# A change to a kernel

A Trainium2 kernel in Tile. Each change is traced through the code before it is run; then its result is given, and at the end why.

## The inputs

From the reference program:

~~~python
D_MODEL = 1024
BATCH = 1
SEQ = 256
DEPTH = 2
HEAD_DIM = 64
N_HEADS_TOTAL = D_MODEL // HEAD_DIM
N_HEADS_A = N_HEADS_TOTAL // 4
N_HEADS_B = N_HEADS_TOTAL // 4
N_HEADS_C = N_HEADS_TOTAL // 2
N_KV_C = N_HEADS_C // 4
N_IDX_HEADS = 4
IDX_DIM = HEAD_DIM
TOPK_MAX = 256
WINDOW = 128
BLOCK = 128
ROPE_THETA = 10000.0
NORM_EPS = 1e-6
MIX_WIDTH = N_HEADS_TOTAL * HEAD_DIM
D_FF = -(-8 * D_MODEL // (3 * 256)) * 256
_COLS = (N_HEADS_A * HEAD_DIM, HEAD_DIM, HEAD_DIM,
         N_IDX_HEADS * IDX_DIM, IDX_DIM, N_IDX_HEADS,
         N_HEADS_B * HEAD_DIM, N_HEADS_B * HEAD_DIM, N_HEADS_B * HEAD_DIM,
         N_HEADS_C * HEAD_DIM, N_KV_C * HEAD_DIM, N_KV_C * HEAD_DIM)
IN_COLS = sum(_COLS)
CTX_LEN = 256
GRID_W = 64
EPS = 1e-6
A_HEADS = 4
A_QK = 128
A_V = 256
A_WIDTH = A_HEADS * A_V
A_CHUNK = 64
F_BIAS_LO = 3.0
F_BIAS_HI = 6.0
B_HEADS = 8
B_QK = 64
B_V = 128
B_WIDTH = B_HEADS * B_V
B_QBLOCK = 128
ROPE_AXIS_DIM = B_QK // 2
C_GROUPS = 4
N_BRANCH = 3
def setup_inputs(seed=0):
    out = dict(first_inputs(seed))
    for name, value in second_inputs(seed + 1).items():
        if name != "x":
            out[name + "_2"] = value
    return out
def setup_inputs(seed=0):
    import zlib
    import numpy as np
    out = dict(_drawn_inputs(seed))
    spreads = {}
    factors = {'ln1': 3.11,
     'ln2': 6.24,
     'qn_a': 8.0,
     'kn_a': 8.0,
     'qn_c': 8.0,
     'kn_c': 8.0,
     'sinks': 8.0,
     'g_out': 5.735,
     'norm_w_2': 8.0,
     'b_ada_2': 3.649,
     'a_norm_w_2': 8.0,
     'q_norm_w_2': 8.0,
     'k_norm_w_2': 8.0,
     'lambda_q1_2': 8.0,
     'lambda_k1_2': 8.0,
     'lambda_q2_2': 6.339,
     'lambda_k2_2': 8.0,
     'subln_w_2': 8.0}
    for name, (base, spread) in spreads.items():
        noise = np.random.default_rng([zlib.crc32(name.encode()), seed]).standard_normal(out[name].shape)
        drawn = base * np.exp(spread * noise) if base else spread * noise
        out[name] = jnp.asarray(drawn.astype(out[name].dtype))
    for name, factor in factors.items():
        out[name] = (out[name] * factor).astype(out[name].dtype)
    return out
~~~

## The kernel

This version passes the check below. Parts that the changes do not touch are left out, as marked.

~~~python
import math
from contextlib import ExitStack
import concourse.bass as bass
import concourse.tile as tile
from concourse import mybir
F32 = mybir.dt.float32
F32R = mybir.dt.float32r
I32 = mybir.dt.int32
AF = mybir.ActivationFunctionType
ALU = mybir.AluOpType
AX = mybir.AxisListType
PSUM = bass.MemoryType.PSUM
# ... lines 13 to 15 left out
L = 256
T2 = 2 * L
DEPTH = 2
KC = D // 128
WB = 256
D_FF = 2816
FC = D_FF // 128
EPS = 1e-6
QA, KA, VA, QI, KI, WI, QB, VB = 0, 256, 320, 384, 640, 704, 708, 1220
# ... lines 25 to 43 left out
class Pipe:
# ... lines 45 to 49 left out
    def add(self, gen, after=(), group=None, limit=0):
        it = Pipe.Item(gen, list(after), group, limit)
        self.waiting.append(it)
        return it
    def advance(self, it):
        try:
            it.due = self.t + (next(it.gen) or 1)
        except StopIteration:
            it.done = True
            self.live.remove(it)
    def step(self, starts=1, only=None):
        self.t += 1
        for it in list(self.live):
            if it.due <= self.t and (only is None or it in only):
                self.advance(it)
        for it in list(self.waiting):
            if starts >= 1 and (only is None or it in only) and all(a.done for a in it.after) and (
                    it.group is None or sum(i.group == it.group for i in self.live) < it.limit):
                starts -= 1
                self.waiting.remove(it)
                self.live.append(it)
                self.advance(it)
        return starts
    def needed(self, items):
        todo, out = list(items), []
        while todo:
            it = todo.pop()
            if it.done or it in out:
                continue
            out.append(it)
            todo += it.after
            if it.group is not None:
                todo += [i for i in self.live if i.group == it.group]
        return out
class Norm:
    pass
class Program:
    def __init__(self, tc, stack, args, out, order=None, upto=None):
        self.tc, self.nc, self.a, self.out, self.stack, self.upto = tc, tc.nc, args, out, stack, upto
        self.dry = order is None
        self.order = [] if self.dry else order
        self.pipe = Pipe()
        self.rate, self.acc = 1, 0.0
        self.pending = []
        self.nd = self.ns = self.nt = 0
        self.half = 0
        self.blk = {}
        self.consumed = set()
        self.split_done = set()
    def pool(self, name, side="left"):
        return self.tc.tile_pool(name=name, bufs=1, side=side, reuse_waits="tile")
    def ps(self, tag):
        return self.psum.tile([128, 512], F32, name="ps_" + tag, tag="ps_" + tag, bufs=self.banks[tag])
    def load_const(self, name, pool):
        src = self.a[name]
        t = pool.tile(list(src.shape), F32, name=name)
        self.nc.scalar.dma_start(t, src)
        return t
    def fetch(self, j):
        kind, kch, pieces = self.order[j]
        bufs = self.wbufs[0]
        i = j - bufs
        if i >= 0 and i not in (self.consumed if self.order[i][0] == "g" else self.split_done):
# ... lines 113 to 115 left out
        v = t[:, :kch * n].rearrange("p (k c) -> p k c", k=kch)
        o = 0
        for name, l, r, c, w in pieces:
            src = self.a[name][l][r:r + 128 * kch, c:c + w]
            self.nc.sync.dma_start(v[:, :, o:o + w], src.rearrange("(k p) c -> p k c", p=128))
# ... lines 121 to 123 left out
    def split_half(self, force=False):
        while self.ns < self.nd and self.order[self.ns][0] == "g":
# ... lines 126 to 129 left out
        w = [i for i in range(j) if self.order[i][0] == "w"]
# ... lines 131 to 133 left out
        kch = self.order[j][1]
        n = sum(p[4] for p in self.order[j][2])
        if self.half == 0:
            for i, nm in ((1, "whi"), (2, "wlo")):
                t = self.wp.tile([128, KC * WB], F32R, name=nm, tag=nm, bufs=self.wbufs[1])
                self.blk[j][i] = t[:, :kch * n].rearrange("p (k c) -> p k c", k=kch)
        k0, k1 = ((0, (kch + 1) // 2), ((kch + 1) // 2, kch))[self.half]
        hi, lo = self.blk[j][1], self.blk[j][2]
        if k1 > k0:
            self.nc.scalar.copy(hi[:, k0:k1], raw[:, k0:k1])
            self.nc.vector.tensor_tensor(lo[:, k0:k1], raw[:, k0:k1], hi[:, k0:k1].bitcast(F32), op=ALU.subtract)
# ... lines 145 to 150 left out
    def ahead(self):
        if self.dry:
            return
        while self.nd < len(self.order) and self.fetch(self.nd):
            self.nd += 1
    def take(self, pieces, kch=KC):
        spec = ("w", kch, tuple(pieces))
        if self.dry:
            self.order.append(spec)
            return Nothing(), Nothing()
        j = self.nt
        assert self.order[j] == spec, (self.order[j], spec)
        self.ahead()
        while j not in self.split_done:
            assert self.split_half(), j
            self.ahead()
        self.nt += 1
        self.cur = j
        return self.blk[j][1], self.blk[j][2]
    def drop(self, back=0):
        if not self.dry:
            w = [i for i in range(self.nt) if self.order[i][0] == "w"]
            self.consumed.add(w[-1 - back])
            self.ahead()
    def take_g(self, name, l, r, c, n):
        spec = ("g", 1, ((name, l, r, c, n),))
        if self.dry:
            self.order.append(spec)
            return Nothing()
        j = self.nt
        assert self.order[j] == spec, (self.order[j], spec)
        self.ahead()
        assert self.nd > j
        self.nt += 1
        self.consumed.add(j)
        return self.blk[j][0][:, 0]
    def tick(self):
        if not self.dry:
            self.split_half()
            self.ahead()
        self.acc = min(self.acc, 0.9) + self.rate
        self.acc = self.pipe.step(self.acc)
    def drain(self, items=None, starts=4, fill=0):
        n = 0
        while True:
            need = self.pipe.needed(items if items is not None else self.pipe.live + self.pipe.waiting)
            if not need:
                return
            self.pipe.step(starts, need)
            if not self.dry:
                self.split_half()
                self.ahead()
            n += 1
            if fill and n % fill == 0:
                self.fill()
    def split(self, src, hi, lo, act=True):
        if act:
            self.nc.scalar.copy(hi, src)
# ... lines 209 to 226 stand in the diff
                 KC)
        self.tick()
    def transposes(self, ps, blocks):
        for o, src in blocks:
            self.nc.tensor.transpose(ps[:, o:o + 128], src, self.ident)
    def rsqrt(self, v, y, t, e=None):
        e = e or self.nc.vector
        e.tensor_scalar(y.bitcast(I32), v.bitcast(I32), -0.5, float(0x5F3759DF), op0=ALU.mult, op1=ALU.add)
        for _ in range(3):
            if e is self.nc.vector:
                e.scalar_tensor_tensor(t, y, -0.5, y, op0=ALU.mult, op1=ALU.mult)
                e.tensor_tensor(t, t, v, op=ALU.mult)
                e.scalar_tensor_tensor(y, t, 1.5, y, op0=ALU.add, op1=ALU.mult)
            else:
                e.tensor_tensor(t, y, y, op=ALU.mult)
                e.tensor_tensor(t, t, v, op=ALU.mult)
                e.tensor_scalar(t, t, -0.5, 1.5, op0=ALU.mult, op1=ALU.add)
                e.tensor_tensor(y, y, t, op=ALU.mult)
    def norm_begin(self, pool, A, xa=None, tag=""):
        n = Norm()
        n.pool, n.A, n.tag = pool, A, tag
        n.xa = pool.tile([128, KC, L], F32, name="xa" + tag) if xa is None else xa
# ... lines 249 to 251 left out
    def norm_chunk(self, n, xt, k):
        nc = self.nc
        sq = n.acc if k == 0 else n.pool.tile([128, L], F32, name="sq" + n.tag, bufs=3)
        nc.scalar.activation(out=sq, in_=xt[:, k], func=AF.Square)
        if 0 < k < KC - 2:
            nc.gpsimd.tensor_tensor(n.acc, n.acc, sq, op=ALU.add)
        elif k:
            n.last.append(sq)
        if n.A is not None:
            nc.scalar.activation(out=n.xa[:, k], in_=xt[:, k], func=AF.Copy, scale=n.A[:, k:k + 1])
    def norm_scale(self, n, xt, A):
        n.A = A
        for k in range(KC):
            self.nc.scalar.activation(out=n.xa[:, k], in_=xt[:, k], func=AF.Copy, scale=A[:, k:k + 1])
    def norm_rstd(self, n):
        nc = self.nc
        ps = self.ps("s")[:, :L]
# ... lines 269 to 272 left out
        nc.scalar.activation(out=y, in_=ps, func=AF.Ln, bias=self.eps)
        nc.scalar.activation(out=y, in_=y, func=AF.Exp, scale=-0.5)
        nc.vector.scalar_tensor_tensor(t, y, -0.5, y, op0=ALU.mult, op1=ALU.mult)
        nc.vector.scalar_tensor_tensor(t, ps, EPS, t, op0=ALU.add, op1=ALU.mult)
        nc.vector.scalar_tensor_tensor(y, t, 1.5, y, op0=ALU.add, op1=ALU.mult)
        n.y = y
    def norm_apply(self, n, sh, hi, lo, o=0):
        nc = self.nc
        hi, lo = hi[:, :, o:o + L], lo[:, :, o:o + L]
# ... lines 282 to 284 left out
        for k in range(KC):
            nc.scalar.activation(out=hi[:, k], in_=n.xa[:, k], func=AF.Identity, bias=sh[:, k:k + 1])
            nc.vector.scalar_tensor_tensor(lo[:, k], n.xa[:, k], sh[:, k:k + 1], hi[:, k].bitcast(F32), op0=ALU.add,
                                           op1=ALU.subtract)
    def conditioning(self):
# ... lines 290 to 292 left out
        nc.scalar.activation(out=th, in_=c, func=AF.Tanh, scale=0.5)
# ... lines 294 to 296 left out
        nc.vector.tensor_scalar(self.c1, th[:, 0, :, None].to_broadcast([128, KC, 32]), 0.5, None, op0=ALU.mult)
        for s in range(2):
            nc.vector.tensor_scalar(self.c2[:, :, 16 * s:16 * s + 16],
                                    th[:, 1 + s, :, None].to_broadcast([128, KC, 16]), 0.5, None, op0=ALU.mult)
    def gemv(self, name, l, g, tw, act, outs):
        nc = self.nc
        q = tw // 128
        ps = self.ps("g")
        for k in range(KC):
# ... lines 306 to 309 left out
            if k < KC - 1:
                yield
        sb = self.pg.tile([128, 512], F32, name="gsb")
        nc.scalar.copy(sb[:, :tw], ps[:, :tw])
        yield
        pt = self.ps("t")
        self.transposes(pt, [(i * 128, sb[:, i * 128:(i + 1) * 128]) for i in range(q)])
        v = pt[:, :q * 128].rearrange("p (q j m) -> p j q m", q=q, j=4)
# ... lines 318 to 320 left out
        yield
    def mod_gemv(self, l, g):
        s = slice(16 * g, 16 * g + 16)
        return self.gemv("w_mod", l, g, 512, self.c1, [(0, self.bmod[:, l, s], self.mod[l][:, s])])
    def ada_gemv(self, l, g):
        s = slice(12 * g, 12 * g + 12)
        return self.gemv("w_ada_2", l, g, 384, self.c2, [(0, self.bada[:, l, s], self.ada[l][0][:, s]),
                                                         (16, self.bada[:, l, s], self.ada[l][1][:, s])])
    def fill(self, n=1):
        for _ in range(n):
            while self.pending:
                try:
                    next(self.pending[0])
                    break
                except StopIteration:
                    self.pending.pop(0)
    def fill_all(self):
        while self.pending:
            self.fill()
    def gain(self, sc, ln, name):
        A = self.const.tile([128, KC], F32, name=name)
        self.nc.vector.scalar_tensor_tensor(A, sc, 1.0, ln, op0=ALU.add, op1=ALU.mult)
        return A
    def tables(self, l):
        nc, a = self.nc, self.a
        rows = self.pc1.tile([128, ROWS1], F32, name="rows1")
        nc.gpsimd.dma_start(rows, a["rows1"][l:l + 1].to_broadcast([128, ROWS1]))
        cosf, sins = self.rope1[:, 0], self.rope1[:, 1]
        tabs = {"i": (cosf, sins)}
        for i, nm in enumerate(("qa", "ka", "qc", "kc")):
            g = rows[:, 64 * i:64 * i + 64]
            t = self.pc1.tile([128, 2, 2, 64], F32, name="tab_" + nm)
            nc.gpsimd.tensor_tensor(t[:, 0], cosf, g[:, None, :].to_broadcast([128, 2, 64]), op=ALU.mult)
            nc.gpsimd.tensor_tensor(t[:, 1, :, :32], sins[:, :, :32],
                                    g[:, None, 32:].to_broadcast([128, 2, 32]), op=ALU.mult)
            nc.gpsimd.tensor_tensor(t[:, 1, :, 32:], sins[:, :, 32:],
# ... lines 357 to 372 stand in the diff
        nc = self.nc
        pa, pipe = self.pa, self.pipe
        tabs, sinks = self.tabs[l]
        mk = self.masks
        causal = lambda i: mk[:, 2:4].rearrange("p a b -> p (a b)")[:, L - 128 * (i + 1):]
        band = lambda i: mk[:, 0:2].rearrange("p a b -> p (a b)")[:, L - 128 * (i + 1):]
        PA = pa.tile([128, 2, 708], F32, name="PA")
        PC = pa.tile([128, 2, 1024], F32, name="PC")
        qkbT = pa.tile([128, 4, L], F32, name="qkbT")
        kk = pa.tile([128, 2, 2, 128], F32, name="kk")
        RC = pa.tile([128, 2, 5, 128], F32, name="RC")
        aT = pa.tile([128, 6, L], F32, name="aT")
        cT = pa.tile([128, 5, L], F32, name="cT")
        madd = pa.tile([128, 2, L], F32, name="madd")
        aB = pa.tile([128, 4, 384], F32, name="aB")
        O = pa.tile([128, 2, 16, 64], F32, name="O")
        ss = pa.tile([128, 2, 15], F32, name="ss")
        rs = pa.tile([128, 2, 15], F32, name="rs")
        st = pa.tile([128, 2, 15], F32, name="sst")
        l2 = pa.tile([128, 2, 16], F32, name="l2")
        nc.vector.memset(l2, EPS)
        def flat(t):
# ... lines 395 to 406 stand in the diff
                return kk[:, i, b // 5]
            c = 128 * b if b < 2 else QI + 128 * (b - 3)
            return PA[:, i, c:c + 128]
        def turn(R, dst, b0, n):
            ps = self.ps("t")
            self.transposes(ps, [(256 * b + 128 * i, R(b0 + b, i)) for b in range(n) for i in range(2)])
            nc.scalar.copy(dst[:, b0:b0 + n], ps[:, :n * L].rearrange("p (b t) -> p b t", b=n))
        def turns(R, dst, parts):
            for b0, n in parts:
                turn(R, dst, b0, n)
            yield
        def idx_score(i):
            n = 128 * (i + 1)
            sc = scratch()
            for e in range(2):
                ps = self.ps("s").rearrange("p (b s) -> p b s", b=2)
                for b in range(2):
                    nc.tensor.matmul(ps[:, b, :n], lhsT=aT[64 * e:64 * e + 64, 3 + b, 128 * i:128 * i + 128],
                                     rhs=aT[64 * e:64 * e + 64, 5, :n], start=True, stop=True)
                nc.scalar.activation(out=sc[:, e:4:2, :n], in_=ps[:, :, :n], func=AF.Relu)
            wi = pa.tile([128, 4], F32, name="wi", bufs=2)
            nc.vector.tensor_scalar(wi, PA[:, i, WI:WI + 4], 0.0625, None, op0=ALU.mult)
            yield
            w0 = pa.tile([128, L], F32, name="idx_w", bufs=2)[:, :n]
            nc.vector.scalar_tensor_tensor(w0, sc[:, 0, :n], wi[:, 0:1], causal(i), op0=ALU.mult, op1=ALU.add)
            for hh in range(1, 4):
                nc.vector.scalar_tensor_tensor(w0, sc[:, hh, :n], wi[:, hh:hh + 1], w0, op0=ALU.mult, op1=ALU.add)
            yield
            for r in range(8):
                m8 = pa.tile([128, 8], F32, name="m8", bufs=2)
                nc.vector.max(m8, w0)
                nc.vector.match_replace(w0, m8, w0, -3e38)
                if r % 2:
# ... lines 440 to 471 stand in the diff
            hs = slice(64 * half, 64 * half + 64)
            parts = [(s, L - 128 * s, slice(256 * s, 256 * s + L - 128 * s)) for s in range(2)]
            for s, n, o in parts:
                ps = self.ps("s")[:, :2 * n].rearrange("p (b t) -> p b t", b=2)
                for b in range(2):
                    nc.tensor.matmul(ps[:, b], lhsT=qkbT[hs, 2 + b, 128 * s:128 * s + 128],
                                     rhs=qkbT[hs, b, 128 * s:], start=True, stop=True)
                nc.scalar.copy(zs[:, :, o], ps)
            nc.scalar.activation(out=sp, in_=zs, func=AF.Abs)
            nc.scalar.activation(out=sp, in_=sp, func=AF.Exp, scale=-1.0)
            nc.scalar.activation(out=sp, in_=sp, func=AF.Ln, bias=1.0)
            yield
            nc.vector.scalar_tensor_tensor(sp, zs, 0.0, sp, op0=ALU.max, op1=ALU.add)
            for o in (0, 256):
                nc.vector.tensor_tensor(sp[:, :, o:o + 128], sp[:, :, o:o + 128],
                                        self.mask("lt")[:, None, :].to_broadcast([128, 2, 128]), op=ALU.mult)
                nc.gpsimd.tensor_tensor(zs[:, :, o:o + 128], zs[:, :, o:o + 128],
                                        self.mask("n_ge")[:, None, :].to_broadcast([128, 2, 128]), op=ALU.add)
            yield 2
            for s, n, o in parts:
# ... lines 492 to 498 left out
            nc.scalar.activation(out=aB[:, half:4:2], in_=zs, func=AF.Exp)
            yield
        def stick_out():
            for i in range(2):
                ps = self.ps("o")[:, :256].rearrange("p (h d) -> p h d", d=64)
                for hh in range(4):
                    nc.tensor.matmul(ps[:, hh], lhsT=aB[:, hh, 128 * i:128 * i + 128],
                                     rhs=PC[:, 0, 64 * hh:64 * hh + 64], start=True, stop=i == 0)
                    if i:
                        nc.tensor.matmul(ps[:, hh], lhsT=aB[:, hh, 256:384], rhs=PC[:, 1, 64 * hh:64 * hh + 64],
# ... lines 509 to 515 stand in the diff
            nm = pa.tile([128, 4], F32, name="nmax", bufs=3)
            ls = pa.tile([128, 4], F32, name="lsum", bufs=3)
            for e in range(2):
                ps = self.ps("s").rearrange("p (b s) -> p b s", b=2)[:, :, :n]
# ... lines 520 to 534 stand in the diff
                nc.vector.tensor_tensor(es, sink, nm, op=ALU.add)
                nc.scalar.activation(out=es, in_=es, func=AF.Exp)
                nc.vector.tensor_tensor(ls, ls, es, op=ALU.add)
            yield 2
            pT = scratch()
            for e in range(2):
                pt = self.ps("t")
                self.transposes(pt, [(256 * b + 128 * k, S[:, 2 * e + b, 128 * k:128 * k + 128])
                                     for b in range(2) for k in range(nk)])
                nc.scalar.copy(pT[:, 2 * e:2 * e + 2, :n], pt.rearrange("p (b t) -> p b t", b=2)[:, :, :n])
            o4, n4 = O[:, i, h0:h0 + 4], l2[:, i, h0:h0 + 4]
            if sink is None:
# ... lines 547 to 550 left out
            nc.vector.scalar_tensor_tensor(n4, lv, EPS, lv, op0=ALU.mult, op1=ALU.mult)
            yield
            po = self.ps("o")[:, :256].rearrange("p (h d) -> p h d", d=64)
            for hh in range(4):
                for k in range(nk):
                    nc.tensor.matmul(po[:, hh], lhsT=pT[:, hh, 128 * k:128 * k + 128], rhs=vs(k), start=k == 0,
                                     stop=k == nk - 1)
            nc.scalar.copy(o4, po.rearrange("p (e b) d -> p e b d", e=2))
            yield
# ... lines 560 to 570 stand in the diff
            w = c1 - c0
            for i in range(2):
# ... lines 573 to 586 stand in the diff
            for j in range(2):
                self.dense_t(ps[:, j * L:j * L + L], W, 128 * j, h, 0, L)
            self.drop()
# ... lines 590 to 628 stand in the diff
    def w_o(self, l, h, norm):
        nc = self.nc
        mod = self.mod[l]
        for b in range(4):
            W = self.take([("w_o", l, 0, 256 * b, 256)])
# ... lines 634 to 640 stand in the diff
            self.drop()
    def swiglu(self, l, h, begin):
        nc, pm = self.nc, self.pm
        mod = self.mod[l]
        ahi = pm.tile([128, FC, L], F32R, name="ahi")
        alo = pm.tile([128, FC, L], F32R, name="alo")
        for f in range(FC):
            W = self.take([("w_gate", l, 0, 128 * f, 128), ("w_up", l, 0, 128 * f, 128)])
            ps = self.ps("mm").rearrange("p (b t) -> p b t", b=2)
            for j in range(2):
                self.dense_t(ps[:, j], W, 128 * j, h, 0, L)
            self.drop()
            th = pm.tile([128, L], F32, name="th", bufs=2)
            nc.scalar.activation(out=th, in_=ps[:, 0], func=AF.Tanh, scale=0.5)
# ... lines 655 to 658 left out
            if f % 3:
                self.fill()
        norm = begin()
        for b in range(4):
            pss = [self.ps("mm")[:, :L] for j in range(2)]
            for k0 in range(0, FC, 8):
                kc = min(8, FC - k0)
                W = self.take([("w_down", l, 128 * k0, 256 * b, 256)], kc)
                for j in range(2):
                    self.dense_t(pss[j], W, 128 * j, (ahi, alo), 0, L, kch=kc, k0=k0, start=k0 == 0,
                                 stop=k0 + kc == FC)
                self.drop()
# ... lines 671 to 684 left out
    def a_gates(self, l, h, rows):
        nc, pa = self.nc, self.pA
# ... lines 687 to 694 left out
        W = self.take([("w_in_2", l, 0, AG, 16)])
        ps = self.ps("mm")
# ... lines 697 to 700 left out
        def work():
            pt = self.ps("t")
# ... lines 703 to 746 left out
    def a_items(self, l, g, qT, kT, v, gates, put):
        nc, pa, pipe = self.nc, self.pA, self.pipe
# ... lines 749 to 753 left out
        hh = pa.tile([128, 4 - t0, 256], F32, name="hA", bufs=2)
# ... lines 755 to 757 left out
        def keys():
            for d in range(2):
                pt = self.ps("t")
# ... lines 761 to 763 left out
        def tile_(T):
            nk = T2 if T >= 2 else L
            rng = [(0, 128 * (T + 1)), (0 if T != 1 else 128, nk)]
            S = self.ps("s")[:, :nk]
# ... lines 768 to 774 left out
            for d in (f, 1 - f):
                k0, k1 = rng[d]
                nc.vector.tensor_tensor_reduce(Md[d][:, k0:k1], cv[:, d, k0:k1], self.dirmask(d, T), 1.0,
                                               ntot[:, d, g:g + 1], ALU.add, ALU.min, mn[:, d:d + 1])
                nc.scalar.activation(out=Md[d][:, k0:k1], in_=Md[d][:, k0:k1], func=AF.Exp, scale=-1.0,
                                     bias=mn[:, d:d + 1])
            nc.vector.tensor_tensor(em, mn, rb[:, T, :, g], op=ALU.subtract)
            nc.scalar.activation(out=em, in_=em, func=AF.Exp)
            for d in (f, 1 - f):
                k0, k1 = rng[d]
# ... lines 785 to 789 left out
            k0, k1 = rng[1 - f]
# ... lines 791 to 795 left out
            pt = self.ps("t")
# ... lines 797 to 806 left out
        def out():
# ... lines 808 to 813 left out
            for j in range(2):
                pt = self.ps("t")
# ... lines 816 to 822 left out
        ts = [pipe.add(tile_(T), [k], "att", 3) for T in tiles]
        return pipe.add(out(), ts)
    def b_prep(self, l, i, n, xT, rows, tabs, rs):
# ... lines 826 to 828 left out
        ss = pb.tile([128, 4, 4], F32, name="ssB", bufs=2)
        rt = pb.tile([128, 4, 4], F32, name="rtB", bufs=2)
        for t in range(t0, 4, 2):
            sq = self.pS.tile([128, T2], F32, name="M1", bufs=2)
# ... lines 833 to 840 left out
        for t in (2, 3):
            x4 = n[:, t].rearrange("p (g b h d) -> p (g b) h d", g=4, b=2, h=2)
            tmp = self.pS.tile([128, T2], F32, name="M1", bufs=2)[:, :256].rearrange("p (g h d) -> p g h d", h=2, d=16)
# ... lines 844 to 858 left out
        for e in range(2):
            pt = self.ps("t")
# ... lines 861 to 866 left out
    def b_items(self, l, p, qT, kT, v, preps, sub, nlam, put, rq):
        nc, pb, pipe = self.nc, self.pB, self.pipe
# ... lines 869 to 872 left out
        so = pb.tile([128, 4, 2], F32, name="soB", bufs=2)
        l2 = pb.tile([128, 4, 2], F32, name="l2B", bufs=2)
        ro = pb.tile([128, 4, 2], F32, name="roB", bufs=2)
        rt = pb.tile([128, 4, 2], F32, name="roT")
        def tile_(T, e):
            nk = T2 if T >= 2 else L
            nm = pb.tile([128, 2], F32, name="nmB", bufs=3)
            ls = pb.tile([128, 2], F32, name="lsB", bufs=3)
            P = [self.pS.tile([128, T2], F32, name=f"M{m}", bufs=3 - m) for m in range(2)]
            S = []
# ... lines 883 to 890 left out
            for m in range(2):
                nc.scalar.activation(out=P[m][:, :nk], in_=S[m], func=AF.Exp, scale=rq[:, T, 2 * e + m:2 * e + m + 1],
                                     bias=nm[:, m:m + 1], accum_out=ls[:, m:m + 1])
# ... lines 894 to 899 left out
            pt = self.ps("t")
# ... lines 901 to 910 left out
        def out():
# ... lines 912 to 919 left out
            for e in range(2):
                pt = self.ps("t")
# ... lines 922 to 926 left out
        ts = [pipe.add(tile_(T, e), preps, "att", 3) for T in tiles for e in range(2)]
        return pipe.add(out(), ts)
    def natural2(self, W, h, tiles, dst, act=True):
# ... lines 930 to 932 left out
                ps = self.ps("mm")
# ... lines 934 to 936 left out
    def branch_c(self, l, h, pc, put):
# ... lines 938 to 945 left out
                ps = self.ps("mm")
# ... lines 947 to 958 left out
                    ps = self.ps("mm")
# ... lines 960 to 968 left out
        def cols(g, PQ):
            s0 = q0 // L
            for j in range(2):
                ps = self.ps("mm")[:, :T2 - q0]
# ... lines 973 to 999 left out
                ps = self.ps("mm")[:, :n]
# ... lines 1001 to 1018 left out
            pg = self.ps("mm")[:, :n]
# ... lines 1020 to 1022 left out
            po = self.ps("mm")[:, :n]
# ... lines 1024 to 1046 left out
                ps = self.ps("mm")[:, :L]
# ... lines 1048 to 1055 left out
    def tables2(self, l, lrows):
# ... lines 1057 to 1061 left out
        tabs = []
# ... lines 1063 to 1102 left out
    def second(self, l, xn, xpool, ctx_ready):
        nc, pipe, h = self.nc, self.pipe, self.h2
# ... lines 1105 to 1107 left out
        left, right = ExitStack(), ExitStack()
# ... lines 1109 to 1111 left out
        rows, tabs, nlam, sub = self.tables2(l, slot())
# ... lines 1113 to 1127 left out
        self.drain([ctx_ready])
# ... lines 1129 to 1133 left out
        self.rate = 1
# ... lines 1135 to 1148 left out
        def head_a(g):
            if g >= 2:
                self.drain([outs[g - 2]], starts=1)
# ... lines 1152 to 1158 left out
            ps = self.ps("mm")
            self.dense_t(ps[:, :n], W, 0, h, q0, T2)
            nc.scalar.copy(qT, ps[:, :n])
            ps = self.ps("mm")
# ... lines 1163 to 1166 left out
        def pair_b(p):
            if p >= 2:
                self.drain([bouts[p - 2]], starts=1)
            self.drain(preps, starts=1)
            preps.clear()
            xT, rs = [], []
            for i, c0 in ((0, BQ), (1, BK)):
# ... lines 1174 to 1179 left out
                rs.append(self.pB.tile([128, 4, 4], F32, name=f"rsB{i}", bufs=2))
# ... lines 1181 to 1193 left out
        self.drain(outs, starts=1)
        poolA.close()
        with self.pool("pC") as pc:
# ... lines 1197 to 1206 left out
            self.drain(bouts, starts=1)
            right.close()
        self.rate = 1
# ... lines 1210 to 1236 left out
    def run(self):
# ... lines 1238 to 1244 left out
        s1 = ExitStack()
        self.psum = s1.enter_context(tc.tile_pool(name="psum1", bufs=1, space=PSUM, reuse_waits="tile"))
        self.banks = {"mm": 2, "s": 2, "t": 2, "o": 1, "g": 1}
        self.pg = s1.enter_context(self.pool("pg"))
        self.ph = s1.enter_context(self.pool("ph"))
# ... lines 1250 to 1256 left out
        nc.vector.memset(self.eps, EPS)
        for nm in ("ident", "bmod_pk", "ln_pk", "bada_pk"):
            setattr(self, {"bmod_pk": "bmod", "ln_pk": "ln", "bada_pk": "bada"}.get(nm, nm),
                    self.load_const(nm, self.const))
# ... lines 1261 to 1264 left out
        self.tabs = [self.tables(0), None]
# ... lines 1266 to 1270 left out
        self.pending = [self.mod_gemv(0, 0)]
        self.fill(2)
        self.norm_rstd(n)
        self.fill_all()
        for l in range(DEPTH):
            mod = self.mod[l]
            self.norm_scale(n, self.x, self.gain(mod[:, 8:16], self.ln[:, l, 0:8], f"A1_{l}"))
            self.pending += [self.mod_gemv(l, 1), self.mod_gemv(l, 2)]
            if l:
                self.pending += [self.ada_gemv(0, 1)]
            h = self.parts()
            if l:
                self.norm_rstd(n)
            self.norm_apply(n, mod[:, 0:8], *h)
            r.close()
            self.rate = 1
            with self.pool("pa") as self.pa:
                h = self.mixing(l, h)
            pn = r.enter_context(self.pool("pn", "right"))
            n = self.norm_begin(pn, self.gain(mod[:, 32:40], self.ln[:, l, 8:16], f"A2_{l}"))
            self.w_o(l, h, n)
            if upto == f"a{l}":
                break
            self.pending += [self.ada_gemv(1, 0), self.ada_gemv(1, 1)] if l else [self.mod_gemv(1, 0),
                                                                                  self.ada_gemv(0, 0)]
            self.norm_rstd(n)
            self.fill(4)
            h = self.parts()
# ... lines 1299 to 1307 left out
            else:
                self.tabs[1] = self.tables(1)
            def begin():
                if ctx_ready is not None:
                    self.drain([ctx_ready])
# ... lines 1313 to 1316 left out
            self.fill_all()
            if upto == f"m{l}":
                break
        if upto is not None and upto[0] != "s":
            r.close()
            p1.close()
            s1.close()
# ... lines 1324 to 1326 left out
        s1.close()
        self.psum = self.stack.enter_context(tc.tile_pool(name="psum2", bufs=1, space=PSUM, reuse_waits="tile"))
        self.banks = {"mm": 2, "s": 3, "t": 2, "o": 1}
# ... lines 1330 to 1333 left out
        if upto == "s0":
# ... lines 1335 to 1339 left out
def constants():
# ... lines 1341 to 1362 left out
    ar = (pos // 64).astype(f)[:, None] * inv
    ac = (pos % 64).astype(f)[:, None] * inv
    cc = np.concatenate([np.cos(ar), np.cos(ar), np.cos(ac), np.cos(ac)], 1)
# ... lines 1366 to 1369 left out
def layout(inp):
# ... lines 1371 to 1376 left out
    st = lambda rows: np.ascontiguousarray(np.stack(rows, 1))
# ... lines 1378 to 1403 left out
    data = layout(inputs)
# ... lines 1405 to 1416 left out
~~~

## The check

Each version is built for the chip and then run in the instruction-level simulator with its race detector on. The run must end, and the outputs must be finite and agree with the reference within bounds. A version can fail by a data race, a semaphore race, a deadlock, NaN or inf, wrong values, a read of memory that it has not written, or a refusal by the build. The simulator fills memory that was never written with NaN and refuses most reads of bytes that still belong to an earlier tile. Tile gives a tile its slot at its first write; tiles of one tag take their slots in the order in which the code first writes them, while other ready work may be reordered; a deadlock over slots is found when the kernel is built. The race detector takes semaphore waits and drains, with what follows from them, as order. Queue order serves between TensorE's matmuls and transposes, except in the row-tile case below; on another engine it does not order a compute instruction's write after an earlier compute instruction's read, whatever the distance. It also counts as data races, when nothing orders them, two engines on one PSUM bank and 32-partition quadrant, reads included; two matmuls from different row tiles of one tiling mode into one bank and quadrant; and two Pool instructions in which different Q7 cores both read or both write the same 16 partitions, the cores being counted from each operand's start partition. A wait on an engine's compute instruction covers its earlier compute instructions. Most reads of SBUF or PSUM bytes last written under another tensor's name are refused, padding included.

## Change 1, to the kernel above

~~~diff
--- before.py
+++ after.py
@@ -209,18 +209,18 @@
         else:
             self.nc.vector.tensor_copy(hi, src)
         self.nc.vector.tensor_tensor(lo, src, hi.bitcast(F32), op=ALU.subtract)
-    def mm3(self, ps, lhs, rhs, lsl, rsl, kch, start=True, stop=True, ticks=()):
+    def mm3(self, ps, lhs, rhs, lsl, rsl, kch, start=True, stop=True, ticks=(), order=None):
         n = 0
-        for k in range(kch):
+        for k in order or range(kch):
             for i, j in ((0, 0), (0, 1), (1, 0)):
                 self.nc.tensor.matmul(ps, lhsT=lsl(lhs[i], k), rhs=rsl(rhs[j], k),
                                       start=start and n == 0, stop=stop and n == 3 * kch - 1)
                 n += 1
             if k in ticks:
                 self.tick()
-    def dense_t(self, ps, W, c0, h, s0, s1, kch=KC, k0=0, start=True, stop=True):
+    def dense_t(self, ps, W, c0, h, s0, s1, kch=KC, k0=0, start=True, stop=True, order=None):
         self.mm3(ps, W, h, lambda t, k: t[:, k, c0:c0 + 128], lambda t, k: t[:, k0 + k, s0:s1], kch,
-                 start=start, stop=stop, ticks=(3,) if s1 - s0 > L else ())
+                 start=start, stop=stop, ticks=(3,) if s1 - s0 > L else (), order=order)
         self.tick()
     def dense_n(self, ps, W, h, s0, c0=None, c1=None):
         self.mm3(ps, h, W, lambda t, k: t[:, k, s0:s0 + 128], lambda t, k: t[:, k] if c0 is None else t[:, k, c0:c1],
@@ -357,16 +357,14 @@
                                     g[:, None, :32].to_broadcast([128, 2, 32]), op=ALU.mult)
             tabs[nm] = (t[:, 0], t[:, 1])
         return tabs, rows[:, 256:264]
-    def rope(self, out, x, tab, heads, i):
-        nc = self.nc
-        tmp = self.pa.tile([128, 4, 64], F32, name="rope_t", bufs=2)[:, :heads]
+    def rope(self, e, out, x, tab, heads, i):
+        pool = e is self.nc.gpsimd
+        tmp = self.pa.tile([128, 4, 64], F32, name=f"rope_t{int(pool)}", bufs=2)[:, :heads]
         tcs, tsn = tab[0][:, i, None, :], tab[1][:, i, None, :]
-        nc.vector.tensor_tensor(tmp[:, :, :32], x[:, :, 32:], tsn[:, :, :32].to_broadcast([128, heads, 32]),
-                                op=ALU.mult)
-        nc.vector.tensor_tensor(tmp[:, :, 32:], x[:, :, :32], tsn[:, :, 32:].to_broadcast([128, heads, 32]),
-                                op=ALU.mult)
-        nc.vector.tensor_tensor(out, x, tcs.to_broadcast([128, heads, 64]), op=ALU.mult)
-        nc.vector.tensor_tensor(out, out, tmp, op=ALU.add)
+        e.tensor_tensor(tmp[:, :, :32], x[:, :, 32:], tsn[:, :, :32].to_broadcast([128, heads, 32]), op=ALU.mult)
+        e.tensor_tensor(tmp[:, :, 32:], x[:, :, :32], tsn[:, :, 32:].to_broadcast([128, heads, 32]), op=ALU.mult)
+        e.tensor_tensor(out, x, tcs.to_broadcast([128, heads, 64]), op=ALU.mult)
+        e.tensor_tensor(out, out, tmp, op=ALU.add)
     def mask(self, name):
         return self.masks[:, MASKS1.index(name)]
     def mixing(self, l, h):
@@ -395,12 +393,16 @@
             return t.rearrange("p h d -> p (h d)")
         def scratch():
             return pa.tile([128, 4, L], F32, name="S", bufs=6)
-        def idx_rope(i):
+        def ki_rope(i):
+            ki = kk[:, i, 1].rearrange("p (h d) -> p h d", d=64)
+            self.rope(nc.vector, ki[:, 0:1], PA[:, i, KI:KI + 64].rearrange("p (h d) -> p h d", d=64), tabs["i"], 1, i)
+            nc.gpsimd.tensor_copy(ki[:, 1:2], ki[:, 0:1])
+        def qi_rope(i):
             qi = PA[:, i, QI:QI + 256].rearrange("p (h d) -> p h d", d=64)
-            self.rope(qi, qi, tabs["i"], 4, i)
-            ki = kk[:, i, 1].rearrange("p (h d) -> p h d", d=64)
-            self.rope(ki[:, 0:1], PA[:, i, KI:KI + 64].rearrange("p (h d) -> p h d", d=64), tabs["i"], 1, i)
-            nc.gpsimd.tensor_copy(ki[:, 1:2], ki[:, 0:1])
+            self.rope(nc.vector, qi, qi, tabs["i"], 4, i)
+        def once(*todo):
+            for f, i in todo:
+                f(i)
             yield
         def blocks_a(b, i):
             if b in (2, 5):
@@ -440,32 +442,34 @@
                     yield
             nc.vector.tensor_scalar(madd[:, i, :n], w0, -2e38, NEG, op0=ALU.is_gt, op1=ALU.mult)
             nc.vector.tensor_tensor(madd[:, i, :n], madd[:, i, :n], causal(i), op=ALU.add)
-        def stats(lo, src, c0, n):
+        def stats(lo, src, c0, nq, nk):
+            n = nq + nk
             for i in range(2):
                 sq = scratch().rearrange("p a b -> p (a b)")[:, :64 * n]
                 nc.scalar.activation(out=sq, in_=src[:, i, c0:c0 + 64 * n], func=AF.Square)
                 nc.vector.tensor_reduce(ss[:, i, lo:lo + n], sq.rearrange("p (h d) -> p h d", d=64), axis=AX.X,
                                         op=ALU.add)
-            v = ss[:, :, lo:lo + n]
+            v = ss[:, :, lo:lo + nq]
+            nc.vector.tensor_scalar(v, v, 64 * EPS, None, op0=ALU.add)
+            v = ss[:, :, lo + nq:lo + n]
             nc.vector.tensor_scalar(v, v, 1.0 / 64, EPS, op0=ALU.mult, op1=ALU.add)
-            self.rsqrt(v, rs[:, :, lo:lo + n], st[:, :, lo:lo + n])
+            self.rsqrt(ss[:, :, lo:lo + n], rs[:, :, lo:lo + n], st[:, :, lo:lo + n], nc.gpsimd)
             yield
         def a_rope(i):
+            e = nc.gpsimd
             v = PA[:, i, 0:320].rearrange("p (h d) -> p h d", d=64)
-            nc.vector.tensor_tensor(v, v, rs[:, i, 0:5, None].to_broadcast([128, 5, 64]), op=ALU.mult)
-            self.rope(v[:, 0:4], v[:, 0:4], tabs["qa"], 4, i)
+            self.rope(e, v[:, 0:4], v[:, 0:4], tabs["qa"], 4, i)
+            e.tensor_tensor(v[:, 4], v[:, 4], rs[:, i, 4:5].to_broadcast([128, 64]), op=ALU.mult)
             ka = kk[:, i, 0].rearrange("p (h d) -> p h d", d=64)
-            self.rope(ka[:, 0:1], v[:, 4:5], tabs["ka"], 1, i)
-            nc.gpsimd.tensor_copy(ka[:, 1:2], ka[:, 0:1])
-            yield
+            self.rope(e, ka[:, 0:1], v[:, 4:5], tabs["ka"], 1, i)
+            e.tensor_copy(ka[:, 1:2], ka[:, 0:1])
         def c_rope(i):
+            e = nc.gpsimd
             v = PC[:, i, 256:896].rearrange("p (h d) -> p h d", d=64)
-            nc.vector.tensor_tensor(v, v, rs[:, i, 5:15, None].to_broadcast([128, 10, 64]), op=ALU.mult)
+            e.tensor_tensor(v[:, 8:10], v[:, 8:10], rs[:, i, 13:15, None].to_broadcast([128, 2, 64]), op=ALU.mult)
+            self.rope(e, RC[:, i, 4].rearrange("p (h d) -> p h d", d=64), v[:, 8:10], tabs["kc"], 2, i)
             for g in range(2):
-                self.rope(RC[:, i, 0:4, 64 * g:64 * g + 64], v[:, 4 * g:4 * g + 4], tabs["qc"], 4, i)
-            yield
-            self.rope(RC[:, i, 4].rearrange("p (h d) -> p h d", d=64), v[:, 8:10], tabs["kc"], 2, i)
-            yield
+                self.rope(e, RC[:, i, 0:4, 64 * g:64 * g + 64], v[:, 4 * g:4 * g + 4], tabs["qc"], 4, i)
         def stick(half):
             zs = pa.tile([128, 2, 384], F32, name="zB", bufs=2)
             sp = pa.tile([128, 2, 384], F32, name="eB", bufs=2)
@@ -509,7 +513,7 @@
                                          start=False, stop=True)
                 nc.scalar.copy(O[:, i, 4:8], ps)
             yield
-        def attend(i, qk, addend, vs, h0, sink):
+        def attend(i, qk, addend, vs, h0, rq, sink):
             nk = i + 1
             n = 128 * nk
             S = scratch()
@@ -520,15 +524,16 @@
                 for b in range(2):
                     q, k = qk(e, b)
                     nc.tensor.matmul(ps[:, b], lhsT=q, rhs=k, start=True, stop=True)
-                nc.vector.scalar_tensor_tensor(S[:, 2 * e:2 * e + 2, :n], ps, 0.125,
-                                               addend[:, None, :].to_broadcast([128, 2, n]),
-                                               op0=ALU.mult, op1=ALU.add)
-            nc.vector.tensor_reduce(nm, S[:, :, :n], axis=AX.X, op=ALU.max)
+                nc.vector.tensor_tensor(S[:, 2 * e:2 * e + 2, :n], ps, addend[:, None, :].to_broadcast([128, 2, n]),
+                                        op=ALU.add)
+            nc.vector.tensor_reduce(nm, S[:, :, :n], axis=AX.X, op=ALU.max, negate=True)
+            nc.vector.tensor_tensor(nm.rearrange("p (e b) -> p e b", e=2), nm.rearrange("p (e b) -> p e b", e=2), rq,
+                                    op=ALU.mult)
             if sink is not None:
-                nc.vector.tensor_tensor(nm, nm, sink, op=ALU.max)
-            nc.vector.tensor_scalar(nm, nm, -1.0, None, op0=ALU.mult)
+                nc.vector.scalar_tensor_tensor(nm, sink, -1.0, nm, op0=ALU.mult, op1=ALU.min)
             for hh in range(4):
-                nc.scalar.activation(out=S[:, hh, :n], in_=S[:, hh, :n], func=AF.Exp, bias=nm[:, hh:hh + 1],
+                nc.scalar.activation(out=S[:, hh, :n], in_=S[:, hh, :n], func=AF.Exp,
+                                     scale=rq[:, hh // 2, hh % 2:hh % 2 + 1], bias=nm[:, hh:hh + 1],
                                      accum_out=ls[:, hh:hh + 1])
             if sink is not None:
                 es = pa.tile([128, 4], F32, name="esink", bufs=2)
@@ -560,11 +565,32 @@
         def attend_c(i, g):
             s = slice(64 * g, 64 * g + 64)
             return attend(i, lambda e, b: (cT[s, 2 * e + b, 128 * i:128 * i + 128], cT[s, 4, :128 * (i + 1)]), band(i),
-                          lambda k: PC[:, k, 896 + 64 * g:960 + 64 * g], 8 + 4 * g, sinks[:, 4 * g:4 * g + 4])
+                          lambda k: PC[:, k, 896 + 64 * g:960 + 64 * g], 8 + 4 * g,
+                          rs[:, i, 5 + 4 * g:9 + 4 * g].rearrange("p (e b) -> p e b", e=2), sinks[:, 4 * g:4 * g + 4])
         def attend_a(i):
             return attend(i, lambda e, b: (aT[64 * e:64 * e + 64, b, 128 * i:128 * i + 128],
                                            aT[64 * e:64 * e + 64, 2, :128 * (i + 1)]), madd[:, i, :128 * (i + 1)],
-                          lambda k: PA[:, k, VA:VA + 64], 0, None)
+                          lambda k: PA[:, k, VA:VA + 64], 0, rs[:, i, 0:4].rearrange("p (b e) -> p e b", e=2), None)
+        def finish(h0, n):
+            w = slice(h0, h0 + n)
+            for i in range(2):
+                sq = scratch().rearrange("p a (b d) -> p (a b) d", d=64)[:, :n]
+                nc.scalar.activation(out=sq, in_=O[:, i, w], func=AF.Square)
+                nc.vector.tensor_reduce(so[:, i, w], sq, axis=AX.X, op=ALU.add)
+            nc.vector.scalar_tensor_tensor(so[:, :, w], so[:, :, w], 1.0 / 64, l2[:, :, w], op0=ALU.mult, op1=ALU.add)
+            self.rsqrt(so[:, :, w], ro[:, :, w], to[:, :, w])
+            for i in range(2):
+                nc.vector.tensor_tensor(O[:, i, w], O[:, i, w], ro[:, i, w, None].to_broadcast([128, n, 64]),
+                                        op=ALU.mult)
+            yield 2
+            for c in range(h0 // 2, (h0 + n) // 2):
+                pt = self.ps("t")
+                self.transposes(pt, [(128 * i, flat(O[:, i, 2 * c:2 * c + 2])) for i in range(2)])
+                nc.scalar.activation(out=ohi[:, c], in_=pt[:, :L], func=AF.Copy, scale=gout[:, c:c + 1])
+                nc.vector.scalar_tensor_tensor(olo[:, c], pt[:, :L], gout[:, c:c + 1], ohi[:, c].bitcast(F32),
+                                               op0=ALU.mult, op1=ALU.subtract)
+                if c % 2:
+                    yield
         def natural(dst, d0, c0, c1):
             W = self.take([("w_in", l, 0, c0, c1 - c0)])
             ps = self.ps("mm")
@@ -573,14 +599,28 @@
                 self.dense_n(ps[:, i * 256:i * 256 + w], W, h, 128 * i)
             self.drop()
             nc.scalar.copy(dst[:, :, d0:d0 + w], ps.rearrange("p (i c) -> p i c", i=2)[:, :, :w])
+        W = self.take([("w_in", l, 0, KA, 128), ("w_in", l, 0, KI, 128)])
+        ps = self.ps("mm").rearrange("p (i c) -> p i c", i=2)
+        for i in range(2):
+            self.dense_n(ps[:, i], W, h, 128 * i)
+        self.drop()
+        nc.scalar.copy(PA[:, :, KI:KI + 68], ps[:, :, 128:196])
+        nc.scalar.copy(PA[:, :, KA:KA + 128], ps[:, :, 0:128])
+        ir = [pipe.add(once((ki_rope, 0), (ki_rope, 1)))]
         natural(PA, QI, QI, KI)
-        natural(PA, KI, KI, QB)
-        ir = [pipe.add(idx_rope(i)) for i in range(2)]
+        ir += [pipe.add(once((qi_rope, i))) for i in (1, 0)]
         it = pipe.add(turns(blocks_a, aT, [(5, 1), (3, 2)]), ir)
+        isc = [pipe.add(idx_score(i), [it]) for i in (1, 0)]
+        natural(PC, 768, VB + 768, VB + 1024)
+        natural(PC, 256, VB + 256, VB + 512)
+        natural(PC, 512, VB + 512, VB + 768)
+        sc = pipe.add(stats(5, PC, 256, 8, 2))
+        cr = [pipe.add(once((c_rope, i)), [sc]) for i in range(2)]
         natural(PA, 0, 0, 256)
-        isc = [pipe.add(idx_score(i), [it]) for i in (1, 0)]
-        natural(PA, 256, 256, QI)
-        sa = pipe.add(stats(0, PA, 0, 5))
+        sa = pipe.add(stats(0, PA, 0, 4, 1))
+        ar = [pipe.add(once((a_rope, i)), [sa]) for i in range(2)]
+        ct = pipe.add(turns(lambda b, i: RC[:, i, b], cT, [(4, 1), (0, 2), (2, 2)]), cr)
+        cc = [pipe.add(attend_c(i, g), [ct], "att", 3) for i in (1, 0) for g in range(2)]
         for b in range(2):
             W = self.take([("w_in", l, 0, QB + 256 * b, 256)])
             ps = self.ps("mm")
@@ -590,39 +630,19 @@
             nc.scalar.activation(out=qkbT[:, 2 * b:2 * b + 2], in_=ps.rearrange("p (j t) -> p j t", j=2), func=AF.Copy,
                                  scale=1.0 if b else 0.125)
         sb = [pipe.add(stick(half)) for half in range(2)]
-        ar = [pipe.add(a_rope(i), [sa]) for i in range(2)]
         at = pipe.add(turns(blocks_a, aT, [(2, 1), (0, 2)]), ar)
-        natural(PC, 768, VB + 768, VB + 1024)
-        natural(PC, 256, VB + 256, VB + 512)
-        natural(PC, 512, VB + 512, VB + 768)
-        sc = pipe.add(stats(5, PC, 256, 10))
-        cr = [pipe.add(c_rope(i), [sc]) for i in range(2)]
-        ct = pipe.add(turns(lambda b, i: RC[:, i, b], cT, [(4, 1), (0, 2), (2, 2)]), cr)
-        cc = [pipe.add(attend_c(i, g), [ct], "att", 3) for i in (1, 0) for g in range(2)]
+        aa = [pipe.add(attend_a(i), [isc[1 - i], at], "att", 3) for i in (1, 0)]
         natural(PC, 0, VB, VB + 256)
-        pipe.add(stick_out(), sb)
-        aa = [pipe.add(attend_a(i), [isc[1 - i], at], "att", 3) for i in (1, 0)]
-        self.drain(starts=2, fill=1)
+        ohi, olo = self.parts()
+        gout = self.ln[:, l, 16:24]
         so = pa.tile([128, 2, 16], F32, name="so")
         ro = pa.tile([128, 2, 16], F32, name="ro")
         to = pa.tile([128, 2, 16], F32, name="to")
-        for i in range(2):
-            sq = scratch().rearrange("p a (b d) -> p (a b) d", d=64)
-            nc.scalar.activation(out=sq, in_=O[:, i], func=AF.Square)
-            nc.vector.tensor_reduce(so[:, i], sq, axis=AX.X, op=ALU.add)
-        nc.vector.scalar_tensor_tensor(so, so, 1.0 / 64, l2, op0=ALU.mult, op1=ALU.add)
-        self.rsqrt(so, ro, to)
-        for i in range(2):
-            nc.vector.tensor_tensor(O[:, i], O[:, i], ro[:, i, :, None].to_broadcast([128, 16, 64]), op=ALU.mult)
-        ohi, olo = self.parts()
-        gout = self.ln[:, l, 16:24]
-        for c in range(KC):
-            pt = self.ps("t")
-            self.transposes(pt, [(128 * i, flat(O[:, i, 2 * c:2 * c + 2])) for i in range(2)])
-            nc.scalar.activation(out=ohi[:, c], in_=pt[:, :L], func=AF.Copy, scale=gout[:, c:c + 1])
-            nc.vector.scalar_tensor_tensor(olo[:, c], pt[:, :L], gout[:, c:c + 1], ohi[:, c].bitcast(F32),
-                                           op0=ALU.mult, op1=ALU.subtract)
-        self.fill_all()
+        b_out = pipe.add(stick_out(), sb)
+        pipe.add(finish(8, 8), cc)
+        pipe.add(finish(0, 4), aa)
+        pipe.add(finish(4, 4), [b_out])
+        self.drain(starts=1, fill=1)
         return ohi, olo
     def parts(self):
         return (self.ph.tile([128, KC, L], F32R, name="hhi"), self.ph.tile([128, KC, L], F32R, name="hlo"))
@@ -634,7 +654,7 @@
             for j in range(2):
                 c = 2 * b + j
                 ps = self.ps("mm")[:, :L]
-                self.dense_t(ps, W, 128 * j, h, 0, L)
+                self.dense_t(ps, W, 128 * j, h, 0, L, order=(4, 5, 6, 7, 0, 1, 2, 3))
                 nc.vector.scalar_tensor_tensor(self.x[:, c], ps, mod[:, 16 + c:17 + c], self.x[:, c],
                                                op0=ALU.mult, op1=ALU.add)
                 self.norm_chunk(norm, self.x, c)
~~~

### Trace

Step 1. Inventory.
- `mm3`/`dense_t` gain `order`, used only by `w_o`.
- `rope` takes an engine, with tags `rope_t0` and `rope_t1`.
- `idx_rope` splits into `ki_rope` and `qi_rope`, wrapped by `once`.
- `stats` gives q and k different scalings and runs `rsqrt` on Pool; `a_rope` and `c_rope` move to Pool and leave q unscaled.
- `attend` takes `rq`, uses a negated max and passes `scale=rq`.
- `finish` normalises O by head range and writes `ohi`/`olo`.
- The first projection becomes one block, KA..384 plus KI..768; the remaining blocks and pipe items are reordered.
- The drain becomes `starts=1, fill=1`, and `self.fill_all()` at the end of `mixing` is gone.

Step 2. Does `order` keep start and stop right? `n` counts trips, not k. The first trip is k=4 with n=0, so start is set; the last has n=23=3*8-1, so stop is set. Both operands use the same k. The sum is complete.

Step 3. Is all of PA written? The first block gives 256..383 and 640..707. `natural` gives 384..639, then 0..255. Together they cover 0..707. `ki_rope` reads 640..703 after its copy.

Step 4. Scaling. For q, `ss + 64*EPS` equals 64(mean+EPS), so `rs` is 0.125 times the old factor, which replaces the dropped 0.125. Keys use 1/64: head 4 for A, and heads 13 and 14 for C. `stats(5, ..., 8, 2)` splits at 13, matching `rs[:, i, 13:15]`. The gain tables and the rotation are linear and commute with the per-row factor.

Step 5. Head order. A: S index 2e+b holds aT block b, half e, which is head 2b+e; the rearrange `(b e) -> p e b` gives the same. C: cT block 2e+b is head 4g+2e+b, and `(e b)` from 5+4g agrees. `nm` is -max, times positive `rq`, then the min with -sink; this is the old value. A masked entry is NEG*rq, or 2*NEG*rq in A where the top-k mask and the causal mask both apply. NEG's value is in lines left out.

Step 6. Pool operands: all are SBUF, and every one starts at partition 0, so each core keeps its own 16 partitions. In `rope` in place, both `tmp` writes read x before `out` overwrites it, and Tile orders them. The `else` arm of `rsqrt` uses only `tensor_tensor` and `tensor_scalar`. `rs` is then read by VectorE and ScalarE under its own name, after `sc` or `sa`.

Step 7. `self.parts()` reuses the single `hhi`/`hlo` slots. The last reader of the old h is `natural(PC, 0, VB, VB + 256)`, which stands before the call. The first write of `ohi` is in `finish`, in the drain. There is no slot cycle. `finish(8,8)` writes chunks 4..7, `finish(0,4)` writes 0 and 1, and `finish(4,4)` writes 2 and 3, so all eight are written before `w_o`. `so` is declared before any generator runs its body.

Step 8. What did the removed `self.fill_all()` guarantee? Before mixing, `pending` is `[mod_gemv(l, 1), mod_gemv(l, 2)]`, plus one ada item at l=1. No printed line of `mixing` fills except the drain. Directly after mixing, `run` executes `self.gain(mod[:, 32:40], ...)`. Those columns are written only by `mod_gemv(l, 2)`, whose slice is 32..47. So the question is whether the drain steps that generator to its end.

Step 9. Fills needed. A gemv yields for k=0..6 (7 calls); call 8 does k=7 and the `gsb` copy; call 9 does the transposes and writes the outs. Call 10 meets StopIteration, pops, and begins the next gemv in the same fill. The second gemv's outs are therefore traced at fill 18.

Step 10. Drain steps available. One tick comes per dense call and one start per tick, because `min(acc, 0.9) + 1` stays below 2.
- t1, t2: first block. t3 starts the ki item, done at t4.
- t5 qi1, t6 qi0, t7 `it`, t8 isc1, t9 isc0.
- `sc` is added after t10: t11 sc, t12 cr0, t13 cr1, t14 sa, t15 ar0, t16 ar1.
- `natural(PC, 0, ...)`: t17 ct, t18 ct done and cc0 starts.

The drain begins at t19.

Step 11. An attend yields 2, 1, 1, so it ends four steps after its start.
- t19 cc1, t20 cc2. At t21 the group limit of 3 blocks cc3, so sb0 starts.
- t22: cc0 done, cc3 starts. t23 sb1, t24 at.
- t25: at done, aa0 starts. t26: cc3 done, aa1 starts.
- sb1 ends at t27 from its printed yields (1, 2, 1); `b_out` starts at t27 and ends at t28.
- t28: `finish(8, 8)` starts, resumes at t30 and t31, ends at t32.
- t29: `finish(4, 4)` starts, ends at t32.
- t30: aa1 done, `finish(0, 4)` starts, resumes at t32, ends at t33.

Steps t19..t33 are 15, so there are 15 fills.

Step 12. Fifteen fills are nine for the first gemv and six for the second, which stands after k=5. Its 512-wide sum is incomplete, and the outs writing `mod[0][:, 32:48]` have not been traced. `w_o` does find columns 16..23, written at fill 9. `gain` reads 32..39 with no earlier write traced. Tile orders only against accesses already traced, so the later write becomes a write after this read. Unseen lines 492-498 and 547-550 could hold a yield, but three more steps on the tail would be needed.

Step 13. Could other code have filled those columns? At l=0 only `mod_gemv(0, 0)` ran, covering 0..15. The printed run lines between mixing and `gain` hold no fill; `self.fill(4)` comes after `w_o`. At l=1, `self.mod[1]` got only group 0. The allocation of `self.mod` is in lines left out.

Step 14. Weighing. The arithmetic, head order, block coverage and slot reuse close. The dropped `fill_all` does not: by count, the drain gives 15 steps where 18 are needed, on every schedule, since this is trace order. The forecast is a read of never-written modulation columns by the `A2_0` gain. It may show as NaN, but the first event is the read itself. The doubt lies in a few unseen yields.

Verdict before the run: it reads memory that it has not written, or goes out of bounds (chance of passing: 19 in 100).

### Result

The version read memory that it had not written, or went out of bounds.

~~~text
RuntimeError: Attempt to read data for sbuf tensor mod0_105 (id: 19) accessed memory that's uninitialized
~~~

## Trying a fix

Steps 8 to 12 found this fault. The message's `mod0_105` is likely the tile behind `self.mod[0]`, whose columns 32 to 39 the `A2_0` gain reads before the second gemv has written them. A repair has to run `pending` to its end after the drain, before `mixing` returns.

~~~diff
--- before.py
+++ after.py
@@ -644,4 +644,5 @@
         pipe.add(finish(4, 4), [b_out])
         self.drain(starts=1, fill=1)
+        self.fill_all()
         return ohi, olo
     def parts(self):
~~~

`fill_all` runs every pending gemv to its last write, at both layers, so `gain` and `w_o` find all modulation columns whatever the number of drain steps. The order of `take_g` calls against `take` calls stays the same in the dry and the real pass, since both run the same code. The risk left is a second fault that the first one hid, such as a race in the Pool code. Chance of passing: 84 in 100.

The patched version passed the check.

The run confirms that `self.fill_all()` after the drain cures the fault; the patched version was not run on a chip. The text's "has to run `pending` to its end" before "`mixing` returns" is too strong: `mod_gemv(l, 2)` must reach its outs before `gain`, so a flush in `run` before `gain` would serve too. The link to `self.mod[0]` rested on a left-out allocation.

## Why change 1 failed

In straight code with no run-time loop, as here, a write traced after a read cannot feed it: Tile orders an access only against those already traced, so program order decides, and it comes from the code. Before the change, the `self.fill_all()` at the end of `mixing` finished every generator before `gain`, however many steps the drain took. A chip would be harmed too: by the code, `gain` would multiply whatever bytes lay in SBUF into the norm's gain (not run).

The trace in hindsight. The forecast was right, by the right cause. Steps 8 to 12 decided it, and recounted, their numbers hold, as does the order of item starts. The last sentence of step 7 is too wide: item bodies run from t3 on, before `so` is declared; what holds is that no `finish` body runs before it. Step 12 left open a yield in the left-out lines of `stick` and `attend`; the result shows that any such yield did not supply enough fills. Step 13 rested on the unseen allocation of `self.mod`; the message settles that the bytes read had no earlier write. The closures on arithmetic and head order are not tested by the failing run. The patched version keeps those parts and passed, which supports them within the check.

To carry over. When a change removes a final flush of background generators or reshapes the loop that steps them, count the calls each generator needs to reach its write against the steps available before the first reader is traced.
